# A change to a kernel

A Trainium2 kernel in Tile. Each change is traced through the code before it is run; then its result is given, and at the end why.

## The inputs

From the reference program:

~~~python
D_MODEL = 1024
BATCH = 1
SEQ = 1024
DEPTH = 2
GRID_W = 64
CTX_LEN = 256
N_MIXERS = 2
EPS = 1e-6
D_RNN = 1024
RG_BLOCKS = 8
RG_BLOCK = D_RNN // RG_BLOCKS
CONV_W = 4
CONV_LEFT = 2
RG_C = 8.0
DA_HEADS = 8
DA_HEAD_DIM = D_MODEL // DA_HEADS // 2
ROPE_THETA = 10000.0
Q_BLOCK = 128
N_EXPERTS = 32
N_GROUPS = 4
EXPERTS_PER_GROUP = N_EXPERTS // N_GROUPS
TOP_K = 2
D_EXPERT = 512
MOE_BLOCK = 128
kernel_name = 'hybrid_rglru_diffattn_groupmoe_block'
_drawn_inputs = setup_inputs
def setup_inputs(seed: int = 0) -> dict:
    key = jax.random.key(seed)
    ks = iter(jax.random.split(key, 40))
    f32 = jnp.float32
    nrm = lambda shape, sc: jax.random.normal(next(ks), shape, f32) * sc
    n_rg = (DEPTH + N_MIXERS - 1) // N_MIXERS
    n_da = DEPTH // N_MIXERS
    D = D_MODEL
    a8 = jax.random.uniform(next(ks), (n_rg, 2, D_RNN), f32, 0.9, 0.999)
    p = a8 ** (1.0 / RG_C)
    rg_lambda = jnp.log(p) - jnp.log1p(-p)
    return {
        'x': nrm((BATCH, SEQ, D), 1.0),
        'c': nrm((BATCH, D), 1.0),
        'ctx': nrm((BATCH, CTX_LEN, D), 1.0),
        'c_ctx': nrm((D,), 1.0),
        'w_mod': nrm((DEPTH, D, 6 * D), 0.5 * D ** -0.5),
        'b_mod': nrm((DEPTH, 6 * D), 0.02),
        'norm1_g': 1.0 + nrm((DEPTH, D), 0.05),
        'norm2_g': 1.0 + nrm((DEPTH, D), 0.05),
        'rg_w_in': nrm((n_rg, D, 2 * D_RNN), D ** -0.5),
        'rg_conv_w': nrm((n_rg, CONV_W, D_RNN), CONV_W ** -0.5),
        'rg_conv_b': nrm((n_rg, D_RNN), 0.02),
        'rg_gate_a_w': nrm((n_rg, 2, RG_BLOCKS, RG_BLOCK, RG_BLOCK), RG_BLOCK ** -0.5),
        'rg_gate_a_b': nrm((n_rg, 2, D_RNN), 0.02),
        'rg_gate_x_w': nrm((n_rg, 2, RG_BLOCKS, RG_BLOCK, RG_BLOCK), RG_BLOCK ** -0.5),
        'rg_gate_x_b': nrm((n_rg, 2, D_RNN), 0.02),
        'rg_lambda': rg_lambda,
        'rg_w_out': nrm((n_rg, D_RNN, D), D_RNN ** -0.5),
        'da_w_qkv': nrm((n_da, D, 3 * D), D ** -0.5),
        'da_lambda': nrm((n_da, 4, DA_HEAD_DIM), 0.1),
        'da_subln_g': 1.0 + nrm((n_da, 2 * DA_HEAD_DIM), 0.05),
        'da_w_o': nrm((n_da, D, D), D ** -0.5),
        'router_w': nrm((D, N_EXPERTS), D ** -0.5),
        'router_bias': nrm((N_EXPERTS,), 0.01),
        'moe_w_gate': nrm((DEPTH, N_EXPERTS, D, D_EXPERT), D ** -0.5),
        'moe_w_up': nrm((DEPTH, N_EXPERTS, D, D_EXPERT), D ** -0.5),
        'moe_w_down': nrm((DEPTH, N_EXPERTS, D_EXPERT, D), D_EXPERT ** -0.5),
        'final_g': 1.0 + nrm((D,), 0.05),
    }
def setup_inputs(seed=0):
    import zlib
    import numpy as np
    out = dict(_drawn_inputs(seed))
    spreads = {}
    factors = {'rg_gate_a_b': 6.961, 'rg_gate_x_b': 4.724, 'da_subln_g': 4.146}
    for name, (base, spread) in spreads.items():
        noise = np.random.default_rng([zlib.crc32(name.encode()), seed]).standard_normal(out[name].shape)
        drawn = base * np.exp(spread * noise) if base else spread * noise
        out[name] = __import__('jax').numpy.asarray(drawn.astype(out[name].dtype))
    for name, factor in factors.items():
        out[name] = (out[name] * factor).astype(out[name].dtype)
    return out
~~~

## The kernel

This version passes the check below. Parts that the changes do not touch are left out, as marked.

~~~python
import math
from contextlib import ExitStack
import numpy as np
import concourse.bass as bass
import concourse.tile as tile
from concourse import mybir
from concourse._compat import with_exitstack
from concourse.masks import make_identity
F32 = mybir.dt.float32
F32R = mybir.dt.float32r
I32 = mybir.dt.int32
AF = mybir.ActivationFunctionType
OP = mybir.AluOpType
AX = mybir.AxisListType
PSUM = bass.MemoryType.PSUM
DRAM = bass.MemoryType.DRAM
P = 128
D = 1024
KD = D // P
S = 1024
C = 256
T = S + C
E = 32
F = 512
KF = F // P
NB = 8
UL = 2 + C + 2 + S + 1
# ... lines 28 to 30 left out
BIG = 1.0e30
# ... lines 32 to 37 left out
NT = 3
NR = 6
HALF = P // 2
Q = P // 4
def hi_lo(nc, hi, lo, src):
    nc.scalar.copy(hi, src)
    nc.vector.tensor_tensor(lo, src, hi.bitcast(F32), OP.subtract)
def mm3(nc, ps, lh, ll, rh, rl, start, stop):
    nc.tensor.matmul(ps, lh, rh, start=start, stop=False)
    nc.tensor.matmul(ps, ll, rh, start=False, stop=False)
    nc.tensor.matmul(ps, lh, rl, start=False, stop=stop)
@with_exitstack
def model(ctx, tc, A, out, dbg=None, stop=None):
# ... lines 51 to 53 left out
    def pool(name, bufs=1, side=None, space=None):
        kw = {}
        if space is not None:
            kw["space"] = space
        if side is not None:
            kw["side"] = side
        return tc.alloc_tile_pool(name=name, bufs=bufs, reuse_waits="tile" if space is not DRAM else "pool", **kw)
    dram = pool("dram", space=DRAM)
    modd = [dram.tile([2, 6 * D], F32, name=f"modd{l}") for l in range(2)]
    hsyd = dram.tile([D - P, T], F32, name="hsyd")
    xd = dram.tile([T, D], F32, name="xd")
    xe = dram.tile([S, D], F32, name="xe")
    od = dram.tile([S, D], F32, name="od")
    h2d = [dram.tile([T, D], F32, name="h2d0"), dram.tile([S, D], F32, name="h2d1")]
    yd = [dram.tile([2 * T, D], F32, name="yd0"), dram.tile([2 * S, D], F32, name="yd1")]
    slotd = [dram.tile([E * T, 3], I32, name="slotd0"), dram.tile([E * S, 3], I32, name="slotd1")]
# ... lines 70 to 76 stand in the diff
    modp = pool("modp")
    vec = modp.tile([P, 104], F32, name="vec")
    crg = modp.tile([P, 16], F32, name="crg")
# ... lines 80 to 87 left out
    nc.sync.dma_start(crow[0:8, :], A["c"].rearrange("o (j p) -> (o j) p", p=P))
    nc.sync.dma_start(crow[8:16, :], A["c_ctx"].rearrange("(j p) -> j p", p=P))
    vrow = pb.tile([104, P], F32, name="vrow")
    for r0, src in ((72, A["rg_lambda"][0].rearrange("d (b p) -> (d b) p", p=P)),
                    (0, A["rg_conv_w"][0].rearrange("k (b p) -> (k b) p", p=P)),
                    (32, A["rg_conv_b"].rearrange("o (b p) -> (o b) p", p=P)),
                    (40, A["rg_gate_a_b"][0].rearrange("d (b p) -> (d b) p", p=P)),
                    (56, A["rg_gate_x_b"][0].rearrange("d (b p) -> (d b) p", p=P)),
# ... lines 96 to 195 left out
    for _ in range(4):
# ... lines 197 to 206 left out
    nc.scalar.activation(t0, t0, AF.Exp, scale=-1.0)
# ... lines 208 to 220 left out
    for _ in mod0:
# ... lines 222 to 236 left out
    raws = {}
    def w_raw(key, src):
        raw = rawp.tile([P, KD, P], F32, name="raw", bufs=2)
        nc.sync.dma_start(raw, src)
        raws[key] = raw
    ws = {}
    def w_split(key):
        raw = raws.pop(key)
        wh = wsp.tile([P, KD, P], F32R, name="wh", bufs=2)
        wl = wsp.tile([P, KD, P], F32R, name="wl", bufs=2)
# ... lines 247 to 282 left out
    def b_trans(t):
        pt = psA.tile([P, KD, P], F32, name="pt", tag="pt", bufs=2)
        transpose_tile(pt, xn.pop(t))
        ht_ps[t] = pt
    def b_evac(t):
        pt = ht_ps.pop(t)
        v = 1 if t < 2 else 0
        h = pb.tile([P, KD, P], F32, name="hT", bufs=3)
        if t % 3 == 2:
            for j in range(KD):
                nc.scalar.activation(h[:, j, :], pt[:, j, :], AF.Identity, bias=mcol[0][:, v, j:j + 1],
                                     scale=mcol[0][:, v, 8 + j:9 + j])
        else:
            wide = lambda a: mcol[0][:, v, a:a + KD].unsqueeze(2).to_broadcast([P, KD, P])
# ... lines 297 to 303 left out
    def proj_piece(ps, w, piece):
        c0, n = piece
        wh, wl = w
# ... lines 307 to 354 left out
    upad = pcp.tile([P, UL], F32, name="upad")
# ... lines 356 to 410 left out
    def recur_a(b, gts):
        uc = uts.pop(b)[0]
        ts = []
        for d in range(2):
# ... lines 415 to 418 left out
            col = slice(d * 8 + b, d * 8 + b + 1)
# ... lines 420 to 425 left out
    def recur_b(gts, ts):
        for d in range(2):
            nc.scalar.activation(ts[d], ts[d], AF.Sqrt)
# ... lines 429 to 444 left out
        nc.vector.tensor_tensor(gts[2], gts[2], gts[3], OP.add)
        return gts[2]
# ... lines 447 to 453 stand in the diff
        return evac
    def y_block(b):
        if b not in ys:
            proj(("y", b), "y", y_evac(b))
        y = ys.pop(b)
        hs = hss.pop(b)
        nc.vector.tensor_tensor(y[:, 0:C], y[:, 0:C], hs[:, 0:C], OP.mult)
        nc.vector.tensor_tensor(y[:, C:T], y[:, C:T], hs[:, XO:UO], OP.mult)
        if b + 1 < NB:
# ... lines 463 to 470 left out
    for b in range(NB - 1):
# ... lines 472 to 524 left out
    htp.release()
    if stop == "c":
        for p_ in (wsp, rawp, modp, const, dram):
            p_.release()
        return
    wsp.release()
    rawp.release()
    modp.release()
    con2 = pool("con2")
    ones = con2.tile([P, P], F32, name="ones")
    nc.gpsimd.memset(ones, 1.0)
    upper = con2.tile([P, P], F32, name="upper")
    nc.gpsimd.affine_select(upper, ones, pattern=[[1, P]], compare_op=OP.is_gt, fill=0.0, base=0,
                            channel_multiplier=-1)
    spacer = con2.tile([1, 1], F32, name="spacer")
    ie = con2.tile([P, E], F32, name="ie")
    nc.gpsimd.iota(ie.bitcast(I32), pattern=[[1, E]], base=0, channel_multiplier=0)
    nc.vector.tensor_scalar(ie, ie.bitcast(I32), 1.0 / 64.0, None, op0=OP.mult)
    rwt = con2.tile([P, KD, E], F32, name="rwt")
# ... lines 544 to 558 stand in the diff
        st = {}
        def weights_pool():
            st["mraw"] = pool("mraw")
            st["raws"] = [st["mraw"].tile([P, 2048], F32, name=f"wr{i}") for i in range(NR)]
        if head is None:
# ... lines 564 to 572 stand in the diff
        def bank(kind, bufs):
            if "ps" in st:
                return st["ps"].tile([P, 512], F32, name=kind, bufs=bufs)
            return head.ps.tile([P, 512], F32, name=kind, tag="m", bufs=3)
        def raw_tile():
            return pd.tile([P, D], F32, name="straw", bufs=3)
        xt, o, h2s, h2t, sts, scat = {}, {}, {}, {}, {}, []
        lgt = pd.tile([P, n, E], F32, name="lgt")
        def load(i):
            if i < n:
                sts[i] = prep(0, raw_tile(), bank, i)
                xt[i] = pd.tile([P, D], F32, name="xres", bufs=3)
                nc.sync.dma_start(xt[i], x_src(i))
        def split(i):
            if i < n:
                src = prep(3, sts[i], bank, i)
                sh = pd.tile([P, KD, P], F32R, name="sth", bufs=2)
                sl = pd.tile([P, KD, P], F32R, name="stl", bufs=2)
                for s_ in src:
                    k = slice(s_[0], s_[0] + s_[1].shape[1])
                    hi_lo(nc, sh[:, k, :], sl[:, k, :], s_[1])
                sts[i] = (sh, sl)
        def matmuls(i, h):
            if i >= n:
                return
            sh, sl = sts[i]
# ... lines 599 to 606 stand in the diff
            raw = pd.tile([P, D], F32, name=name, bufs=bufs)
            nc.sync.dma_start(raw, w_src[j * P:(j + 1) * P, :])
# ... lines 609 to 620 stand in the diff
        def rows_load():
            gt = raw_tile()
            nc.sync.dma_start(gt, A["norm2_g"][l].partition_broadcast(P))
            for v in sorted({variant(t) for t in range(n)}):
                g1 = pd.tile([P, D], F32, name=f"gate{v}", bufs=1)
                bcast_mod(g1, l, v, 2)
                g2, s2, _ = mod_rows(pd, l, v, 3, 4, "norm2_g", f"m{v}", gt)
                rows[v] = (g1, g2, s2)
            nc.vector.memset(macc, 0.0)
            nc.gpsimd.iota(row[:, :, :, 0], pattern=[[0, 2], [P, n]], base=0, channel_multiplier=1)
            nc.gpsimd.iota(row[:, :, :, 1], pattern=[[N, 2], [P, n]], base=0, channel_multiplier=1)
# ... lines 632 to 635 left out
            p = o.pop((i, h))
            nc.vector.tensor_tensor(p, p, rows[variant(i)][0][:, c], OP.mult)
            nc.vector.tensor_tensor(xt[i][:, c], p, xt[i][:, c], OP.add)
        def norm(i):
            _, g2, s2 = rows[variant(i)]
            x1 = xt.pop(i)
            nc.gpsimd.dma_start(x_dst(i), x1)
            h2 = pd.tile([P, D], F32, name="h2", bufs=2)
            ss = pd.tile([P, 1], F32, name="ss2", bufs=2)
            nc.scalar.activation(h2, x1, AF.Square, accum_out=ss)
            rstd = pd.tile([P, 1], F32, name="rstd2", bufs=2)
            rsqrt(pd, rstd, ss, 1, "r2")
            nc.vector.scalar_tensor_tensor(h2, x1, rstd, g2, op0=OP.mult, op1=OP.mult)
            nc.vector.tensor_tensor(h2, h2, s2, OP.add)
            nc.gpsimd.dma_start(h2d[l][i * P:(i + 1) * P, :], h2)
            h2s[i] = h2
        def trans(i):
            h2 = h2s.pop(i)
            h2t[i] = pd.tile([P, D], F32, name="h2t", bufs=1).rearrange("p (j t) -> p j t", j=KD)
            for g in range(2):
                pt = bank("pt2", 2).rearrange("p (a b) -> p a b", a=4)
                for j in range(4):
                    k = 4 * g + j
                    nc.tensor.transpose(pt[:, j, :], h2[:, k * P:(k + 1) * P], ident)
                nc.scalar.copy(h2t[i][:, 4 * g:4 * g + 4, :], pt)
        def logits(i):
            dst = bank("lg", 1)[:, 0:E]
            t = h2t.pop(i)
            for j in range(KD):
                nc.tensor.matmul(dst, t[:, j, :], rwt[:, j, :], start=(j == 0), stop=(j == KD - 1))
            nc.scalar.copy(lgt[:, i, :], dst)
        picks = {}
        def router(a, m):
            mx = max(g[1] for g in groups)
            B3, B4 = [P, m, E], [P, 2, m, E]
# ... lines 671 to 720 left out
        def slots(a, m):
            oh, t4, ei, mt = picks.pop(a)
            B4 = [P, 2, m, E]
            rk = bank("rk", 1)
# ... lines 725 to 748 left out
        def pick(i):
            while due:
                slots(*due.pop())
            if i in ends:
                due.append(ends[i])
                router(*ends[i])
        if head is None:
# ... lines 756 to 765 left out
            split(1)
# ... lines 767 to 769 left out
            for i in range(n):
# ... lines 771 to 773 left out
                for c in range(3 * i, min(3 * i + 3, NR)):
                    w_chunk(l, st["raws"][c], c // 6, c % 6)
                matmuls(i + 1, 0)
                resid(i + 1, 0)
                if i > 0:
                    logits(i - 1)
                split(i + 2)
                matmuls(i + 1, 1)
# ... lines 782 to 788 stand in the diff
            load(0)
            head.second(0)
            for j in range(4):
                w_split(j)
            for i in range(1, n + 1):
                head.first(i, lambda: prep(1, sts[i - 1], bank, i - 1))
                prep(2, sts[i - 1], bank, i - 1)
# ... lines 796 to 804 left out
                if i > 3:
                    logits(i - 4)
                split(i - 1)
# ... lines 808 to 815 left out
                if i > 3:
                    pick(i - 4)
            head.close()
            st["ps"] = pool("psD", space=PSUM)
            weights_pool()
            for c in range(NR):
                w_chunk(l, st["raws"][c], c // 6, c % 6)
            matmuls(n - 1, 0)
            norm(n - 2)
            resid(n - 1, 0)
            trans(n - 3)
            logits(n - 3)
            matmuls(n - 1, 1)
            resid(n - 1, 1)
            norm(n - 1)
            trans(n - 2)
# ... lines 832 to 850 stand in the diff
            c0 = t * P + C if t < XT else (t - XT) * P
            for k in ([slice(0, KD - 1)] if t > 0 else [slice(0, KD - 2), slice(KD - 2, KD - 1)]):
                nc.sync.dma_start(v[:, k, :], hsyd.rearrange("(b p) t -> p b t", p=P)[:, k, c0:c0 + P])
            return raw
        c0 = t * P + C if t < XT else (t - XT) * P
        first = [(0, v[:, :KD - 1, :])] if t > 0 else [(0, v[:, :KD - 2, :]), (KD - 2, v[:, KD - 2:KD - 1, :])]
        return first + [(KD - 1, ylast[:, c0:c0 + P].unsqueeze(1))]
# ... lines 858 to 883 stand in the diff
                last.extend((xt[:, 0, :], xt[:, 1, :]))
        def split(e, c):
            if e < E:
                k = 6 * e + c
                hi, lo = parts[c]
                nc.scalar.copy(hi, raws[k % NR])
                (nc.vector if c < 4 else nc.gpsimd).tensor_tensor(lo, raws[k % NR], hi.bitcast(F32), OP.subtract)
                load((k + NR) // 6, (k + NR) % 6)
        def part(c, j):
            return [w.rearrange("p (j f) -> p j f", j=j) for w in parts[c]]
        xh = pm.tile([P, KD, P], F32R, name="xh")
        xl = pm.tile([P, KD, P], F32R, name="xl")
        xp = pm.tile([P, KD, P], F32R, name="xp")
        hm = pm.tile([P, F], F32, name="hm")
        um = pm.tile([HALF, F], F32, name="um")
        hh = pm.tile([P, KF, P], F32R, name="hh")
        hl = pm.tile([P, KF, P], F32R, name="hl")
        ym = pm.tile([P, D], F32, name="ym")
        curs = [[pm.tile([b - a, 3], I32, name=f"cur{i}_{a}") for a, b in ROWS] for i in range(2)]
        tabj = pm.tile([P, 1, 3], I32, name="tabj")
        p_x = ps.tile([P, KD, P], F32, name="p_x")
        p_g = ps.tile([P, F], F32, name="p_g")
        p_u = ps.tile([P, F], F32, name="p_u")
        p_h = ps.tile([P, KF, P], F32, name="p_h")
        p_y = ps.tile([P, 2, 512], F32, name="p_y")
        scat = []
        def gather(dst, idx):
            nc.gpsimd.indirect_dma_start(out=dst, out_offset=None, in_=h2d[l][0:N, :],
                                         in_offset=bass.IndirectOffsetOnAxis(ap=idx, axis=0),
                                         bounds_check=N - 1, oob_is_err=False)
# ... lines 914 to 958 left out
        def down(c):
            dh, dl = part(4 + c, 2)
            todo = [(j, h, slice(h * 512, h * 512 + 512)) for j in range(2) for h in range(2)]
            for j, h, n in todo:
                nc.tensor.matmul(p_y[:, h, :], hh[:, 2 * c + j, :], dh[:, j, n], start=(c == 0 and j == 0), stop=False)
                nc.tensor.matmul(p_y[:, h, :], hh[:, 2 * c + j, :], dl[:, j, n], start=False, stop=False)
            for j, h, n in todo:
                nc.tensor.matmul(p_y[:, h, :], hl[:, 2 * c + j, :], dh[:, j, n], start=False, stop=(c == 1 and j == 1))
        def scatter(src, idx):
            nc.gpsimd.memset(spacer, 0.0)
            si = nc.gpsimd.indirect_dma_start(out=yd[l][0:2 * N, :],
                                              out_offset=bass.IndirectOffsetOnAxis(ap=idx, axis=0),
                                              in_=src, in_offset=None, bounds_check=2 * N - 1, oob_is_err=False)
# ... lines 972 to 974 left out
        def count(tab, e, n, engines=None):
            kw = {} if engines is None else {"engines": engines}
# ... lines 977 to 982 stand in the diff
        def y_out(e):
            cur = curs[e % 2]
            nc.scalar.activation(ym, p_y.rearrange("p h n -> p (h n)"), AF.Copy, scale=cur[0][:, 2:3].bitcast(F32))
            scatter(ym[:HALF], cur[0][:HALF, 1:2])
            with tc.If(quarters[e] > 2):
                scatter(ym[HALF:HALF + Q], cur[1][:, 1:2])
                with tc.If(quarters[e] > 3):
                    scatter(ym[HALF + Q:], cur[2][:, 1:2])
        def take(e, tabs):
            for cur, tab in zip(curs[e % 2], tabs):
                nc.gpsimd.tensor_copy(cur, tab)
            if len(tabs) == 1:
                for cur, (a, b) in zip(curs[e % 2][1:], ROWS[1:]):
# ... lines 996 to 1002 stand in the diff
                    with tc.If(quarters[e] > 3):
                        gather(xb[HALF + Q:], t[2][:, e, 0:1])
# ... lines 1005 to 1011 stand in the diff
            for c in range(2):
                down(c)
            y_out(e)
# ... lines 1015 to 1021 stand in the diff
                        take(e, tab)
                    with small.Else():
                        if b + 1 < NT:
                            gather_if(e, b + 1)
                        gate_up_full()
                        take(e, tab)
# ... lines 1028 to 1050 stand in the diff
            if e > 0:
                split(e, 0)
# ... lines 1053 to 1061 stand in the diff
            if e > 0:
# ... lines 1063 to 1071 stand in the diff
                gate_up_full()
                blocks(e, 1, n4)
        h_t()
        for c in range(2):
# ... lines 1076 to 1081 stand in the diff
            nc.sync.dma_start(xfs[1], A["final_g"].partition_broadcast(P))
            return pm, last + xfs[:2]
        pm.release()
    moe(0, T, *mraw)
    mraw[0].release()
    htp = pool("ht1", side="right")
    hth = htp.tile([P, KD, T], F32R, name="hth")
    htl = htp.tile([P, KD, T], F32R, name="htl")
    pa = pool("pa", side="right")
    pw = pool("pw", side="right")
    con3 = pool("con3")
    pq = pool("pq")
    pe_ = pool("pe")
    psE = pool("psE", space=PSUM)
    wqkv = A["da_w_qkv"][0].rearrange("(j p) n -> p j n", p=P)
    qkvw = {}
    qraw = {}
    def qkv_load(h):
        for s_ in range(3):
            for k in range(2):
                raw = pw.tile([P, 4, P], F32, name="qraw", bufs=6)
                c0 = s_ * D + h * P
                nc.sync.dma_start(raw, wqkv[:, k * 4:(k + 1) * 4, c0:c0 + P])
                qraw[(h, s_, k)] = raw
    def qkv_split(h, eng):
        wh = pw.tile([P, KD, 384], F32R, name="qwh", bufs=1)
        wl = pw.tile([P, KD, 384], F32R, name="qwl", bufs=1)
        for s_ in range(3):
            for k in range(2):
                sl = (slice(None), slice(k * 4, k * 4 + 4), slice(s_ * P, s_ * P + P))
                raw = qraw.pop((h, s_, k))
                nc.scalar.copy(wh[sl], raw)
                eng.tensor_tensor(wl[sl], raw, wh[sl].bitcast(F32), OP.subtract)
        qkvw[h] = (wh, wl)
    cost = pa.tile([P, XT, HD], F32, name="cost")
    sint = pa.tile([P, XT, HD], F32, name="sint")
    nc.sync.dma_start(cost, A["rope_cos"].rearrange("(t p) d -> p t d", p=P))
    nc.sync.dma_start(sint, A["rope_sin"].rearrange("(t p) d -> p t d", p=P))
    nlam = pq.tile([P, 1], F32, name="nlam")
    ssq = con3.tile([P, XT, HEADS], F32, name="ssq")
    sub = con3.tile([P, 1], F32, name="sub")
    nc.sync.dma_start(sub, A["da_subln_g"].rearrange("o p -> p o"))
    nc.vector.tensor_scalar(sub, sub, 1.0 - LAMBDA_INIT, None, op0=OP.mult)
    lvp = pw.tile([P, 4, P], F32, name="qraw", bufs=6).rearrange("p a b -> p (a b)")
    lv = lvp[:, 0:4 * HD].rearrange("p (a d) -> p a d", a=4)
    nc.sync.dma_start(lvp[:, 0:4 * HD], A["da_lambda"][0].rearrange("a d -> (a d)").partition_broadcast(P))
    lp = lvp[:, 4 * HD:6 * HD].rearrange("p (a d) -> p a d", a=2)
    ls = pe_.tile([P, 2], F32, name="ls")
    nc.vector.tensor_tensor(lp, lv[:, 0::2, :], lv[:, 1::2, :], OP.mult)
    nc.vector.tensor_reduce(ls, lp, AX.X, OP.add)
    nc.scalar.activation(ls, ls, AF.Exp)
    nc.vector.tensor_tensor(nlam, ls[:, 1:2], ls[:, 0:1], OP.subtract)
    nc.vector.tensor_scalar(nlam, nlam, -LAMBDA_INIT, None, op0=OP.add)
    KT, KL, KC, V = [], [], [], []
    def kv_tiles(pl, i):
        KT.append(pl.tile([P, 2, T], F32R, name=f"KT{i}"))
        KL.append(pl.tile([P, T], F32R, name=f"KL{i}"))
        KC.append(pl.tile([P, C], F32R, name=f"KC{i}"))
        V.append((pq if i == 0 else pl).tile([P, TT, P], F32, name=f"V{i}"))
    kv_tiles(pa, 0)
    QS = {}
    QK = {}
    def qkv(h, t, pp, tag, nb):
        wh, wl = qkvw[h]
# ... lines 1146 to 1148 left out
        for j in range(KD):
            mm3(nc, acc[:, :n], hth[:, j, tc_], htl[:, j, tc_], wh[:, j, c0:c0 + n], wl[:, j, c0:c0 + n],
                j == 0, j == KD - 1)
        nc.scalar.copy(V[h % 2][:, t, :], acc[:, n - P:n])
        qk = pa.tile([P, 4, 2, HD], F32, name="qk", bufs=3)
# ... lines 1154 to 1169 left out
    def qk_t(h, t, pp, tag, nb):
        qk = QK.pop((h, t))
        b = h % 2
        pt = pp.tile([P, 4, P], F32, name="qkt", tag=tag, bufs=nb)
        tc_ = slice(t * P, (t + 1) * P)
        for i in range(0 if t < XT else 2, 4):
            nc.tensor.transpose(pt[:, i, :], qk[:, i, :, :].rearrange("p a d -> p (a d)"), ident)
        if t < XT:
            qs = pq.tile([P, 2, P], F32R, name="QS", bufs=9)
            QS[(h, t)] = qs
            nc.scalar.copy(qs, pt[:, 0:2, :])
        nc.scalar.copy(KT[b][:, :, tc_], pt[:, 2:4, :])
        def low():
            if t < XT:
                nc.vector.tensor_tensor(qs[HD:P, 0, :], pt[HD:P, 0, :], qs[HD:P, 0, :].bitcast(F32), OP.subtract)
                nc.vector.tensor_tensor(qs[0:HD, 1, :], pt[0:HD, 1, :], qs[0:HD, 1, :].bitcast(F32), OP.subtract)
                nc.vector.tensor_tensor(KL[b][0:HD, tc_], pt[0:HD, 2, :], KT[b][0:HD, 0, tc_].bitcast(F32), OP.subtract)
            else:
                nc.vector.tensor_tensor(KC[b][:, (t - XT) * P:(t - XT + 1) * P], pt[:, 2, :],
                                        KT[b][:, 0, tc_].bitcast(F32), OP.subtract)
            nc.vector.tensor_tensor(KL[b][HD:P, tc_], pt[HD:P, 3, :], KT[b][HD:P, 1, tc_].bitcast(F32), OP.subtract)
# ... lines 1191 to 1197 stand in the diff
    qkv_split(0, nc.vector)
    ex, ey, ez, er, hps, eh = {}, {}, {}, {}, {}, {}
    def e_load_y(t):
        ey[t] = pe_.tile([P, D], F32, name="cy0", bufs=5)
        ez[t] = pe_.tile([P, D], F32, name="cy1", bufs=2)
        nc.sync.dma_start(ey[t], yd[0][t * P:(t + 1) * P, :])
        nc.sync.dma_start(ez[t], yd[0][T + t * P:T + (t + 1) * P, :])
    def e_load_x(t):
        ex[t] = pe_.tile([P, D], F32, name="cx", bufs=3)
        nc.sync.dma_start(ex[t], xd[t * P:(t + 1) * P, :])
    def e_sum(t, eng):
        eng.tensor_tensor(ey[t], ey[t], ez.pop(t), OP.add)
    def e_scale(t):
        nc.vector.tensor_tensor(ey[t], ey[t], grow[0 if t < XT else 1], OP.mult)
        if t == XT - 1:
            e_gate(1)
    def e_add(t, eng):
        eng.tensor_tensor(ex[t], ex[t], ey[t], OP.add)
# ... lines 1216 to 1229 left out
    def e_evac(t):
        pt = hps.pop(t)
        v = 0 if t < XT else 1
        h = eh[t].rearrange("p (j t) -> p j t", j=KD)
        for j in range(KD):
            nc.scalar.activation(h[:, j, :], pt[:, j, :], AF.Identity, bias=mcol[1][:, v, j:j + 1],
                                 scale=mcol[1][:, v, 8 + j:9 + j])
        nc.scalar.copy(hth[:, :, t * P:(t + 1) * P], h)
    def e_low(t):
        h = eh.pop(t).rearrange("p (j t) -> p j t", j=KD)
        c = slice(t * P, (t + 1) * P)
        nc.vector.tensor_tensor(htl[:, :, c], h, hth[:, :, c].bitcast(F32), OP.subtract)
    def on(t, f, *args):
        if 0 <= t < TT:
            return f(t, *args)
    e_load_x(0)
    e_load_y(0)
    e_load_y(1)
    e_load_x(1)
    e_sum(0, nc.vector)
    e_scale(0)
    e_add(0, nc.vector)
    e_root(0)
    e_load_y(2)
    e_load_x(2)
# ... lines 1255 to 1272 left out
    for t in range(TT):
        on(t + 5, e_load_y)
        on(t + 4, e_load_x)
# ... lines 1276 to 1287 left out
    psE.release()
    pe_.release()
    pf = pool("pf")
    kv_tiles(pf, 1)
# ... lines 1292 to 1298 stand in the diff
    flat = sc_.rearrange("p h t -> p (h t)")
    SP = [[(0, 512), (512, 512), (1024, 256)], [(0, 256), (256, 512), (768, 512)]]
    stat = {}
    ots = {}
    def scores(h, i, late=None):
        b = h % 2
        qs = QS.pop((h, i))
        def piece(half, k, first):
            c0, n = SP[half][k]
            o = flat[:, half * T + c0:half * T + c0 + n]
# ... lines 1309 to 1322 left out
    def softmax(h, i):
        st = pf.tile([P, 8], F32, name="st", bufs=3)
# ... lines 1325 to 1331 left out
    def weigh(h, i):
        st = stat[(h, i)]
# ... lines 1334 to 1336 left out
    def w_t():
        for g in range(3):
            n = 4 if g < 2 else 2
            pt = psF.tile([P, 4, P], F32, name="wtp", tag="m", bufs=3)
# ... lines 1341 to 1344 left out
    def p_v(h, i):
        st = stat.pop((h, i))
# ... lines 1347 to 1398 left out
    class last_head:
        ps = psF
        @staticmethod
        def first(i, more=None):
            if i < XT:
                step(HEADS - 1, i, more)
            else:
                w_t()
                more()
                p_v(*prev.pop())
            if i == 0:
                pw.release()
                pa.release()
                htp.release()
        @staticmethod
        def second(i):
            if i < XT:
                weigh(HEADS - 1, i)
            if i == 0:
                rsqrt_alu(pf, ssq[:, :, 0:HEADS - 1], ssq[:, :, 0:HEADS - 1], XT * (HEADS - 1), "ors", P)
        @staticmethod
        def close():
            psF.release()
            pf.release()
            pq.release()
    def st1(step, raw, bank, t):
        h = HEADS - 1
        c = h * P
        if step == 0:
            nc.sync.dma_start(raw[:, 0:c], od[t * P:(t + 1) * P, 0:c])
            return raw
        if step == 1:
            for k in range(h):
                d = slice(k * P, (k + 1) * P)
                nc.scalar.activation(raw[:, d], raw[:, d], AF.Copy, scale=ssq[:, t, k:k + 1])
            return
        if step == 2:
            rsqrt_alu(con3, ssq[:, t, h:], ssq[:, t, h:], 1, "orl", P)
            nc.vector.tensor_scalar(raw[:, c:], ots.pop(t), ssq[:, t, h:], None, op0=OP.mult)
            return
        res = []
        for g in range(2):
            pt = bank("pt2", 2).rearrange("p (a b) -> p a b", a=4)
            for j in range(4):
                k = 4 * g + j
                nc.tensor.transpose(pt[:, j, :], raw[:, k * P:(k + 1) * P], ident)
# ... lines 1445 to 1451 stand in the diff
    for t in range(XT):
        y0 = pz.tile([P, D], F32, name="cy0", bufs=XT)
        y1 = pz.tile([P, D], F32, name="cy1", bufs=XT)
# ... lines 1455 to 1512 left out
~~~

## The check

Each version is built for the chip and then run in the instruction-level simulator with its race detector on. The run must end, and the outputs must be finite and agree with the reference within bounds. A version can fail by a data race, a semaphore race, a deadlock, NaN or inf, wrong values, a read of memory that it has not written, or a refusal by the build. The simulator fills memory that was never written with NaN and refuses most reads of bytes that still belong to an earlier tile. Tile gives a tile its slot at its first write; tiles of one tag take their slots in the order in which the code first writes them, while other ready work may be reordered; a deadlock over slots is found when the kernel is built.

## Change 1, to the kernel above

~~~diff
--- before.py
+++ after.py
@@ -70,7 +70,7 @@
     const = pool("const")
     ident = const.tile([P, P], F32, name="ident")
     make_identity(nc, ident)
-    yp = pool("yp", side="right")
+    wide = const.tile([P, T], F32, name="wide")
     htp = pool("ht", side="right")
     hth = htp.tile([P, KD, T], F32R, name="hth")
     htl = htp.tile([P, KD, T], F32R, name="htl")
@@ -447,7 +447,7 @@
     hss = {}
     ys = {}
     def y_evac(b):
-        ys[b] = upad[:, 0:T] if b == NB - 2 else yp.tile([P, T], F32, name="y")
+        ys[b] = upad[:, 0:T] if b == NB - 2 else wide
         def evac(i, ps):
             c0, n = PIECES[i]
             nc.scalar.activation(ys[b][:, c0:c0 + n], ps[:, :n], AF.Gelu_apprx_tanh)
@@ -544,15 +544,54 @@
     nc.sync.dma_start(rwt, A["router_w"].rearrange("(j p) e -> p j e", p=P))
     rbt = con2.tile([P, E], F32, name="rbt")
     nc.sync.dma_start(rbt, A["router_bias"].partition_broadcast(P))
-    nblk = con2.tile([P, E], I32, name="nblk")
-    nq = con2.tile([P, E], I32, name="nq")
+    nblk = con2.tile([1, E], I32, name="nblk")
+    nq = con2.tile([1, E], I32, name="nq")
+    perm = con2.tile([1, E], I32, name="perm")
+    pmat = con2.tile([E, E], F32, name="pmat")
+    turn = con2.tile([E, 4, 2, 4], F32, name="turn")
+    for b in range(2):
+        for s_ in range(4):
+            r0, up = (8 if s_ > 1 else 0) + 7 * b, b == 0
+            if s_ % 2:
+                r0, up = 31 - r0, not up
+            nc.gpsimd.iota(turn[:, :, b, s_].bitcast(I32), pattern=[[1 if up else -1, 4]], base=r0, channel_multiplier=0)
+    nc.vector.tensor_copy(turn, turn.bitcast(I32))
+    ecol = con2.tile([E, 1], F32, name="ecol")
+    nc.gpsimd.iota(ecol.bitcast(I32), pattern=[[0, 1]], base=0, channel_multiplier=1)
+    nc.vector.tensor_copy(ecol, ecol.bitcast(I32))
+    tie = con2.tile([E, E + 1], F32, name="tie")
+    nc.vector.tensor_copy(tie[:, 0:E], ie[0:E])
+    nc.vector.tensor_scalar(tie[:, E:], ecol, 1.0 / 64.0, None, op0=OP.mult)
+    for e, v in ((0, -BIG), (1, BIG)):
+        nc.vector.memset(tie[:, e:e + 1], v)
+        nc.vector.tensor_scalar(pmat[:, 0:1], ecol, float(e), v, op0=OP.is_equal, op1=OP.mult)
+        nc.vector.tensor_tensor(tie[:, E:], tie[:, E:], pmat[:, 0:1], OP.add)
     def w_chunk(l, raw, e, c):
+        at = (lambda w: w[l][e]) if isinstance(e, int) else (
+            lambda w: w[l][bass.ds(e, 1)].rearrange("o k n -> (o k) n"))
         if c < 4:
-            w = A["moe_w_gate" if c % 2 == 0 else "moe_w_up"][l][e, (c // 2) * 512:(c // 2) * 512 + 512, :]
+            w = at(A["moe_w_gate" if c % 2 == 0 else "moe_w_up"])[(c // 2) * 512:(c // 2) * 512 + 512, :]
             nc.sync.dma_start(raw.rearrange("p (j f) -> p j f", j=4), w.rearrange("(p j) f -> p j f", p=P))
         else:
-            w = A["moe_w_down"][l][e].rearrange("(p j) n -> p j n", p=P)[:, (c - 4) * 2:(c - 4) * 2 + 2, :]
+            w = at(A["moe_w_down"]).rearrange("(p j) n -> p j n", p=P)[:, (c - 4) * 2:(c - 4) * 2 + 2, :]
             nc.sync.dma_start(raw.rearrange("p (j n) -> p j n", j=2), w)
+    def turns(macc, ct, cu):
+        nc.tensor.matmul(ct[0:E, 0:E], ones[:, 0:E], macc, start=True, stop=True)
+        nc.tensor.matmul(ct[0:E, E:E + 1], macc, ones[:, 0:1], start=True, stop=True)
+        key = con2.tile([E, E + 1], F32, name="key", bufs=1)
+        col = con2.tile([E, 2], F32, name="kcol", bufs=1)
+        nc.vector.tensor_tensor(key, ct[0:E, 0:E + 1], tie, OP.subtract)
+        nc.vector.tensor_copy(col[:, 0:1], ct[0:E, E:E + 1])
+        nc.vector.tensor_scalar(pmat, key[:, 0:E], key[:, E:], None, op0=OP.is_gt)
+        nc.vector.tensor_reduce(col[:, 1:2], pmat, AX.X, OP.add)
+        nc.vector.tensor_scalar(pmat, turn.rearrange("e a b s -> e (a b s)"), col[:, 1:2], None, op0=OP.is_equal)
+        nc.tensor.matmul(cu[0:1, 0:E], col[:, 0:1], pmat, start=True, stop=True)
+        nc.tensor.matmul(cu[0:1, E:2 * E], ecol, pmat, start=True, stop=True)
+        nc.vector.tensor_scalar(nq, cu[0:1, 0:E], 31.0, None, op0=OP.add)
+        nc.vector.tensor_scalar(nq, nq, 5, None, op0=OP.arith_shift_right)
+        nc.vector.tensor_copy(perm, cu[0:1, E:2 * E])
+        nc.vector.tensor_scalar(nblk, cu[0:1, 0:E], 127.0, None, op0=OP.add)
+        nc.vector.tensor_scalar(nblk, nblk, 7, None, op0=OP.arith_shift_right)
     def post_mixer(l, N, variant, prep, w_src, x_src, x_dst, groups, w_col=None, head=None):
         n = N // P
         rsqrt = rsqrt_alu
@@ -564,9 +603,8 @@
             weights_pool()
         else:
             head.first(0)
-        wop = pool("wop", side="right")
-        wh = wop.tile([P, KD, D], F32R, name="woh")
-        wl = wop.tile([P, KD, D], F32R, name="wol")
+        gup = pool("gup", side="right")
+        parts = [(gup.tile([P, 2 * D], F32R, name=f"wh{i}"), gup.tile([P, 2 * D], F32R, name=f"wl{i}")) for i in range(4)]
         pd = pool("pd", side="right")
         if head is None:
             st["ps"] = pool("psD", space=PSUM)
@@ -599,8 +637,11 @@
             c = slice(h * 512, h * 512 + 512)
             o[i, h] = bank("o", 4)
             for j in range(KD):
-                mm3(nc, o[i, h], sh[:, j, :], sl[:, j, :], wh[:, j, c], wl[:, j, c], j == 0, j == KD - 1)
+                wh, wl = w_part(j)
+                mm3(nc, o[i, h], sh[:, j, :], sl[:, j, :], wh[:, c], wl[:, c], j == 0, j == KD - 1)
         wraw = {}
+        def w_part(j):
+            return [w[:, (j % 2) * D:(j % 2 + 1) * D] for w in parts[j // 2]]
         def w_load(j):
             name, bufs = [("h2", 2), ("h2", 2), ("xres", 3), ("xres", 3), ("h2t", 1), ("gate0", 1), ("gm0", 1),
                           ("sm0", 1)][j]
@@ -609,12 +650,17 @@
             wraw[j] = raw
         def w_split(j):
             raw = wraw.pop(j)
+            wh, wl = w_part(j)
             if w_col is None:
-                hi_lo(nc, wh[:, j, :], wl[:, j, :], raw)
+                hi_lo(nc, wh, wl, raw)
             else:
-                nc.scalar.activation(wh[:, j, :], raw, AF.Copy, scale=w_col)
-                nc.vector.scalar_tensor_tensor(wl[:, j, :], raw, w_col, wh[:, j, :].bitcast(F32), op0=OP.mult,
-                                               op1=OP.subtract)
+                nc.scalar.activation(wh, raw, AF.Copy, scale=w_col)
+                nc.vector.scalar_tensor_tensor(wl, raw, w_col, wh.bitcast(F32), op0=OP.mult, op1=OP.subtract)
+        def e_split(c):
+            hi, lo = parts[c]
+            nc.scalar.copy(hi, st["raws"][c])
+            nc.vector.tensor_tensor(lo, st["raws"][c], hi.bitcast(F32), OP.subtract)
+            w_chunk(l, st["raws"][(6 + c) % NR], 1, c)
         rows = {}
         macc = pd.tile([P, E], F32, name="macc")
         row = pd.tile([P, 2, n, 4], I32, name="row")
@@ -782,7 +828,6 @@
                 if i > 0:
                     pick(i - 1)
                 trans(i)
-            logits(n - 1)
         else:
             for j in range(KD):
                 w_load(j)
@@ -832,19 +877,14 @@
             logits(n - 2)
             pick(n - 2)
             trans(n - 1)
-            logits(n - 1)
+        e_split(0)
+        logits(n - 1)
         pick(n - 1)
         pick(n)
-        ct = bank("rk", 1)
-        nc.tensor.matmul(ct[:, :E], ones, macc, start=True, stop=True)
-        nc.vector.tensor_scalar(nq, ct[:, :E], 31.0, None, op0=OP.add)
-        nc.vector.tensor_scalar(nq, nq, 5, None, op0=OP.arith_shift_right)
-        nc.vector.tensor_scalar(nblk, ct[:, :E], 127.0, None, op0=OP.add)
-        nc.vector.tensor_scalar(nblk, nblk, 7, None, op0=OP.arith_shift_right)
+        turns(macc, bank("rk", 1), bank("lg", 1))
         st["ps"].release()
         pd.release()
-        wop.release()
-        return st["mraw"], st["raws"]
+        return st["mraw"], st["raws"], gup, parts
     def st0(step, raw, ps, t):
         v = raw.rearrange("p (b t) -> p b t", b=KD)
         if step == 0:
@@ -858,26 +898,44 @@
     def x_in(t):
         return A["x"][0, t * P:(t + 1) * P, :] if t < XT else A["ctx"][0, (t - XT) * P:(t - XT + 1) * P, :]
     mraw = post_mixer(0, T, lambda t: 0 if t < XT else 1, st0, A["rg_w_out"][0], x_in,
-                      lambda t: xd[t * P:(t + 1) * P, :], [(0, 4), (4, 3), (7, 3)])
-    yp.release()
-    def moe(l, N, mraw, raws, keep=False):
+                      lambda t: xd[t * P:(t + 1) * P, :], [(0, 4), (4, 4), (8, 2)])
+    def moe(l, N, mraw, raws, gup, parts, keep=False):
         last = []
-        gup = pool("gup", side="right")
+        gup2 = pool("gup2", side="right")
         pm = pool("pm")
         ps = pool("psM", space=PSUM)
         ROWS = ((0, P), (HALF, HALF + Q), (HALF + Q, P))
         tabs = [[pm.tile([b - a, E, 3], I32, name=f"tab{j}_{a}") for a, b in ROWS[:1 if j else 3]] for j in range(NT)]
+        rtab = [pm.tile([P, E, 3], I32, name=f"rtab{j}") for j in range(NT)]
+        ctab = [pm.tile([P, 3, E], F32, name=f"ctab{j}") for j in range(NT)]
+        ttab = [pm.tile([E, 3, P], F32, name=f"ttab{j}") for j in range(NT)]
         def tab_load(j):
-            nc.gpsimd.dma_start(tabs[j][0], slotd[l][j * P * E:(j + 1) * P * E, :].rearrange("(p e) c -> p e c", e=E))
+            nc.gpsimd.dma_start(rtab[j], slotd[l][j * P * E:(j + 1) * P * E, :].rearrange("(p e) c -> p e c", e=E))
+        def tab_t(j):
+            nc.vector.tensor_copy(ctab[j][:, 0:2, :], rtab[j][:, :, 0:2].rearrange("p e c -> p c e"))
+            nc.vector.tensor_copy(ctab[j][:, 2, :], rtab[j][:, :, 2].bitcast(F32))
+            pt = (p_g, p_u, p_h.rearrange("p k t -> p (k t)"))[j][0:E, 0:3 * P].rearrange("e (c p) -> e c p", c=3)
+            for c in range(3):
+                nc.tensor.transpose(pt[:, c, :], ctab[j][:, c, :], ident)
+            nc.vector.tensor_copy(ttab[j], pt)
+        def tab_turn(j):
+            pt = p_y[:, j % 2, 0:3 * E].rearrange("p (c e) -> p c e", c=3)
+            for c in range(3):
+                nc.tensor.matmul(pt[:, c, :], ttab[j][:, c, :], pmat, start=True, stop=True)
+            nc.vector.tensor_copy(tabs[j][0][:, :, 0:2], pt[:, 0:2, :].rearrange("p c e -> p e c"))
+            nc.vector.tensor_copy(tabs[j][0][:, :, 2].bitcast(F32), pt[:, 2, :])
             for tab, (a, b) in zip(tabs[j][1:], ROWS[1:]):
                 nc.vector.tensor_copy(tab, tabs[j][0][a:b])
-        xfs = [pm.tile([P, D], F32, name=f"xf{i}") for i in range(3)]
+        xfs = [pm.tile([P, D], F32, name=f"xf{i}") for i in range(2)] + [wide[:, 0:D]]
         xes = [pm.tile([P, D], F32, name=f"xe{i}") for i in range(2)]
-        parts = [(gup.tile([P, 2048], F32R, name=f"wh{i}"), gup.tile([P, 2048], F32R, name=f"wl{i}")) for i in range(6)]
+        parts = parts + [(gup2.tile([P, 2 * D], F32R, name=f"wh{i}"), gup2.tile([P, 2 * D], F32R, name=f"wl{i}"))
+                         for i in (4, 5)]
         def load(e, c):
             raw = raws[(6 * e + c) % NR]
             if e < E:
-                w_chunk(l, raw, e, c)
+                if e not in who:
+                    who[e] = count(perm, e, E - 1, (mybir.EngineType.SP,))
+                w_chunk(l, raw, who[e], c)
             elif keep and c < N // (2 * P):
                 xt = raw.rearrange("p (a d) -> p a d", a=2)
                 nc.sync.dma_start(xt, xd[2 * c * P:2 * (c + 1) * P, :].rearrange("(a p) d -> p a d", p=P))
@@ -977,6 +1035,7 @@
             return nc.values_load(tab[0:1, e:e + 1], min_val=0, max_val=n,
                                   skip_runtime_bounds_check_because="an expert has at most N tokens", **kw)
         quarters = {}
+        who = {1: 1}
         def know(e):
             if e < E:
                 quarters[e] = count(nq, e, N // Q, (mybir.EngineType.Pool,))
@@ -996,7 +1055,7 @@
                     nc.vector.tensor_copy(cur, tabs[0][a:b])
         def first_block(e):
             if e < E:
-                t, xb = tabs[0], xfs[e % 3]
+                t, xb = table(e, 0), xfs[e % 3]
                 gather(xb[:HALF], t[0][:HALF, e, 0:1])
                 with tc.If(quarters[e] > 2):
                     gather(xb[HALF:HALF + Q], t[1][:, e, 0:1])
@@ -1005,7 +1064,7 @@
         def gather_if(e, b):
             if e < E:
                 with tc.If(quarters[e] > 4 * b):
-                    gather(xes[e % 2], tabs[b][0][:, e, 0:1])
+                    gather(xes[e % 2], table(e, b)[0][:, e, 0:1])
         def next_block(e, xb):
             h_t()
             x_t(xb)
@@ -1015,7 +1074,7 @@
         def blocks(e, b, n4):
             with tc.If(n4 > 4 * b):
                 if b < NT:
-                    tab = [t[:, e, :] for t in tabs[b]]
+                    tab = [t[:, e, :] for t in table(e, b)]
                     next_block(e, xes[e % 2])
                     with tc.If(n4 <= 4 * b + 2) as small:
                         gate_up_half()
@@ -1028,23 +1087,31 @@
                         blocks(e, b + 1, n4)
                 else:
                     with tc.For_i(b, count(nblk, e, N // P), 1) as j:
-                        nc.gpsimd.dma_start(tabj[:, 0, :], slotd[l].rearrange("(j p e) c -> j p e c", e=E, p=P)[
-                            bass.ds(j, 1), :, e, :].rearrange("o p c -> (o p) c"))
+                        me = count(perm, e, E - 1, (mybir.EngineType.Pool,))
+                        nc.gpsimd.dma_start(tabj, slotd[l].rearrange("(j p e) c -> j p e c", e=E, p=P)[
+                            bass.ds(j, 1), :, bass.ds(me, 1), :].rearrange("o p e c -> (o p) e c"))
                         gather(xes[e % 2], tabj[:, 0, 0:1])
                         next_block(e, xes[e % 2])
                         gate_up_full()
                         take(e, [tabj[:, 0, :]])
-        for e in range(3):
-            know(e)
-        for xb in xfs + xes:
+        for j in range(NT):
+            tab_load(j)
+        for xb in xfs[:2]:
             nc.vector.memset(xb, 0.0)
-        tab_load(0)
+        raw0 = [rtab[0]] + [pm.tile([Q, 2, 3], I32, name=f"raw0_{a}") for a, _ in ROWS[1:]]
+        for t, (a, b) in zip(raw0[1:], ROWS[1:]):
+            nc.vector.tensor_copy(t, rtab[0][a:b, 0:2, :])
+        table = lambda e, j: tabs[j] if e > 1 else raw0 if j == 0 else [rtab[j]]
+        know(0)
         first_block(0)
+        know(1)
         first_block(1)
-        for j in range(1, NT):
-            tab_load(j)
-        for c in range(4):
-            split(0, c)
+        know(2)
+        split(0, 1)
+        for j in range(NT):
+            tab_t(j)
+        split(0, 2)
+        split(0, 3)
         for e in range(E):
             n4 = count(nq, e, N // Q)
             know(e + 3)
@@ -1053,9 +1120,18 @@
                 h_t()
             x_t(xfs[e % 3])
             if e == 0:
+                for c in range(4, 6):
+                    split(0, c)
+                for xb in xfs[2:] + xes:
+                    nc.vector.memset(xb, 0.0)
                 gather_if(0, 1)
+            if e == 1:
+                for j in range(NT):
+                    tab_turn(j)
+                first_block(2)
             gather_if(e + 1, 1)
-            first_block(e + 2)
+            if e > 0:
+                first_block(e + 2)
             if e > 0:
                 for c in range(1, 4):
                     split(e, c)
@@ -1063,9 +1139,10 @@
                 down(0)
                 down(1)
                 y_out(e - 1)
-            take(e, [t[:, e, :] for t in tabs[0]])
-            for c in range(4, 6):
-                split(e, c)
+            take(e, [t[:, e, :] for t in table(e, 0)])
+            if e > 0:
+                for c in range(4, 6):
+                    split(e, c)
             with tc.If(n4 <= 2) as small:
                 gate_up_half()
             with small.Else():
@@ -1076,6 +1153,7 @@
             down(c)
         y_out(E - 1)
         ps.release()
+        gup2.release()
         gup.release()
         if keep:
             bcast_mod(xfs[0], l, 0, 5)
@@ -1191,7 +1269,7 @@
         return low
     grow = {}
     def e_gate(v):
-        grow[v] = pe_.tile([P, D], F32, name="grow", bufs=1)
+        grow[v] = wide[:, 0:D]
         bcast_mod(grow[v], 0, v, 5)
     e_gate(0)
     qkv_load(0)
@@ -1292,7 +1370,7 @@
     qkv_load(1)
     qkv_split(1, nc.vector)
     psF = pool("psF", space=PSUM)
-    p1 = pf.tile([P, T], F32, name="p1")
+    p1 = wide
     p2 = pf.tile([P, T], F32, name="p2")
     wT = pf.tile([P, TT, P], F32, name="wT")
     sc_ = psF.tile([P, 2, T], F32, name="sc")
@@ -1445,7 +1523,7 @@
             res.append((4 * g, pt))
         return res
     mraw = post_mixer(1, S, lambda t: 0, st1, A["da_w_o"][0], lambda t: xe[t * P:(t + 1) * P, :],
-                      lambda t: xd[t * P:(t + 1) * P, :], [(0, 4), (4, 3), (7, 1)], sub, last_head)
+                      lambda t: xd[t * P:(t + 1) * P, :], [(0, 4), (4, 2), (6, 2)], sub, last_head)
     pm, (*xlast, gz, fg) = moe(1, S, *mraw, keep=True)
     pz = pool("pz")
     zy = []
~~~

### Trace

1. Hunks in order.
- 70: pool `yp` goes; `wide` [128,1280] F32 is added to `const`.
- 447: `ys[b]` uses `wide`.
- 544: `nblk`, `nq` become [1,E]; `perm`, `pmat`, `turn`, `ecol`, `tie` are new; `w_chunk` takes a register index; `turns` is new.
- 564, 599, 609: `wop` becomes four pairs of `parts` in `gup`; `w_part` and `e_split` are new.
- 782, 832: `logits(n - 1)` moves after `e_split(0)`; `turns` uses banks "rk" and "lg".
- 858: layer 0 groups become (0,4),(4,4),(8,2); `gup2`, `rtab`, `ctab`, `ttab`, `tab_t`, `tab_turn` are new; `xfs[2]` is `wide`.
- 977 to 1063: `who`, `table`, a dynamic `tabj` load, a new start order.
- 1191, 1292: `grow` and `p1` become `wide`.
- 1445: layer 1 groups go from (0,4),(4,3),(7,1) to (0,4),(4,2),(6,2).

2. Does `turn` hold every rank once? For b=0, s=0..3 it holds a, 31-a, 8+a, 23-a. For b=1 it holds 7-a, 24+a, 15-a, 16+a. With a=0..3 that gives 0-3, 28-31, 8-11, 20-23, 4-7, 24-27, 12-15, 16-19: all 32. Position 0 is rank 0 and position 1 is rank 31.

3. Do experts 0 and 1 keep those positions, since their weights load before the ranking? `tie` column 0 is -BIG, so its key is count+BIG, the highest, rank 0. Column 1 is +BIG, the lowest, rank 31. The row key in `tie[:, E:]` gets the same term, and BIG absorbs both sides equally, so `is_gt` of an expert with itself is false. Other keys differ by at least 1/64. `who = {1: 1}` and `table` for e<=1 agree with this.

4. Are the `turns` matmuls legal? `ct[0:E, 0:E]` has K=128, M=32. `cu[0:1, 0:E]` has K=32, M=1. Two start=True groups share a bank, but each is a single matmul, and the Trainium skill's PSUM page says that the first flag clears bits and not data, so the first results survive. `key` takes one PSUM input and one SBUF input. Counts reach at most 1280, and `perm` is the one-hot product of `ecol`. The `perm` product rests on `pmat` being one-hot, from steps 2 and 3.

5. Can `wide` hold two live values? In the recurrent part the old "y" tile had one slot, so its next write already had to follow the previous reads, and `upad` still serves b=6. `ylast` appears to be the last y, read until `post_mixer(0)` ends; its assignment is not printed. `xfs[2]` is first written by the memset in moe, later in code. `grow[1]` is written after `e_scale(XT-1)` has used `grow[0]`. `p1` follows the e phase. The `wide` lambda in `b_evac` is local to that function. Tile orders accesses to one tile.

6. Weight chunks: `e_split(0)` reads raws[0] (expert 0, chunk 0), then loads expert 1, chunk 0 into raws[6%6]=raws[0]. In moe `split(0, 1..3)` and then 4,5 do the rest, and `split(0,0)` is gone as it should be. At e=1, `split(1,0)` calls `load(2,0)`, which reads `perm[2]` on SP. At e=31 the load has e=32 and takes the other branch. parts[0] previously held projection rows j=0,1; its overwrite comes after the last `matmuls` in code.

7. Tables: `tab_t` puts 384 columns in p_g, p_u and p_h, each one bank. `tab_turn` at e=1 writes p_y columns 0:96. Could a partial down sum be live there? `down(0)`, `down(1)` of e-1 follow `tab_turn` in the code, and `down(0)` opens with start true, so no sum is broken. Padding bits in column 2 pass through a float product; the padding constant is in left-out lines, so that stays unjudged.

8. First trips: e=0 takes `xfs[0]`, set to zero before its gather; `xfs[1]` likewise. `xfs[2:]` and `xes` are set to zero at e=0 before `gather_if(0, 1)`. At e=1 the calls are `first_block(2)` and `first_block(3)`; the latter reuses xfs[0], already consumed by `x_t` at e=0. quarters[2] and [3] are known. The raw0 tiles are [32,2,3] and indexed by e<=1.

9. Space in moe(0), bytes: raws 49152; gup plus gup2 98304; printed pm tiles 1920+1152+1152+4608+8192+8192+12288+4096+4096+4096 and about 290 small, about 50080; con2 about 3300; const 5632. The sum is about 206500 against about 212,800. Left-out tiles keep it open, but no printed line exceeds the limit. Pools release in stack order: ps, gup2, gup.

10. Do the new groups meet the calls to `pick`? `pick(i)` runs `router(*ends[i])` only for an i in `ends`. The definition of `ends` is left out. The key can be inferred: the router needs logits of tiles a to a+m-1, and `pick(n)` must be able to drain `due`. Were the last group keyed n, `pick(n)` would append it after its `while due` loop, and no later call would run `slots`. So the last group's key is below n, which fits a+m-1.

11. Layer 0, n=10: the loop calls `pick(i - 1)` for i=1..9, giving 0..8, then `pick(9)` and `pick(10)`. Keys 3, 7, 9 are all called.

12. Layer 1, n=8, head path: `for i in range(1, n + 1)` with `if i > 3: pick(i - 4)` gives 0, 1, 2, 3, 4 at i=4..8. After `head.close()` the lines are printed without a gap (818 to 831): `norm(n - 2)`, `trans(n - 3)`, `logits(n - 3)`, `matmuls`, `norm(n - 1)`, `trans(n - 2)`. Then the hunk has `logits(n - 2)`, `pick(n - 2)`, which is 6, then `pick(n - 1)`=7 and `pick(n)`=8. Is 5 ever called? No printed line calls `pick(n - 3)`. The old keys 3, 6, 7 avoided it; the new ones are 3, 5, 7. The group (4,2) never reaches `router` or `slots`. Lines 796-804 and 808-815 are left out, but an extra pick there would be odd beside the regular `pick(i - 4)`.

13. Consequence: tiles 4 and 5 of layer 1, tokens 512 to 767, get no expert choice, slot or count. No table row names their destinations, so `scatter` never writes rows 512..767 and 1536..1791 of `yd[1]`. The final loop makes `y0` and `y1` for every t in range(XT), presumably loaded from `yd[1]` in left-out lines; no printed line sets `yd` to zero. Those rows keep the NaN fill, and the output sum needs them. Nothing waits on the missing group, so no hang arises; Tile derives dependencies from issued instructions.

14. Weighing: the ranking, the table turn, the reuse of `wide` and the early split hold on the printed lines. The missed key 5 is met on every schedule in layer 1. With `yd[1]` never cleared, the expected sign is NaN; were it cleared in an unseen line, wrong values would follow instead. The space margin is a lesser risk. The forecast is NaN.

Verdict before the run: it produces NaN or inf (chance of passing: 10 in 100).

### Result

The version produced NaN or inf.

~~~text
NonfiniteError: yd1_68 has 131072 nan elements, 100%
~~~

## Trying a fix

Steps 12 and 13 found it. The 131072 NaN elements are 128 rows of 1024 of `yd1`, one token tile read whole. Layer 1's new group (4, 2) needs `pick(n - 3)`; adding it keeps the change's groups, which restoring (4, 3), (7, 1) would undo.

~~~diff
--- before.py
+++ after.py
@@ -871,4 +871,5 @@
             trans(n - 3)
             logits(n - 3)
+            pick(n - 3)
             matmuls(n - 1, 1)
             resid(n - 1, 1)
~~~

The calls now give 0 to 8 in layer 1 without a gap: `router(4, 2)` runs at 5, after its logits, `slots(4, 2)` at 6, the last group at 7 and 8. No new tile name, pool or bank tag appears, so space should hold. The left-out bodies of `router` and `slots` may restrict their order against `matmuls(n - 1, 1)`, and wrong values that the NaN hid may follow; both seem smaller risks. Chance of passing: 86 in 100.

The patched version passed the check.

The run confirms that routing the group at 5 is enough, and no wrong values were hidden behind the NaN; the patched version was not run on a chip. The patch cures the fault and gives up nothing of the change. The keys of `ends` and the bodies of `router` and `slots` are in left-out lines, so the try's call order rested partly on likely contents, which the pass supports. No other printed place needs the same call.

## Why change 1 failed

The rule is in the code: `pick(i)` starts a group only `if i in ends`, so each group's key must be among the indices that the calls pass. Before the change, the same calls were safe because layer 1 had no key 5.

NaN comes from the simulator's fill. A chip would be harmed too (not run): those tokens would add whatever DRAM held, without their experts' output.

The trace in hindsight. The forecast was right, in the kind of failure too. Steps 12 and 13 decided it.

Step 8 is false in "The raw0 tiles are [32,2,3]": `raw0 = [rtab[0]] + ...` starts with a [128,32,3] tile, and only the other two are [32,2,3]. The verdict does not depend on it.

Steps 10 and 12 inferred the keys of `ends` and the absence of another pick in left-out lines. Step 13 guessed the loads of `y0` and `y1` and that nothing clears `yd`. The failing run and the pass of the patched version support these inferences. The build also got through, so the space doubt of step 9 is closed for this version.

To carry over. When a change regroups tiles that a hand-unrolled pipeline processes at fixed indices, list every index the calls pass, the tail after the loop included, and check that each group's trigger index is among them, separately for each path and size.
